# A change to a kernel

A Trainium2 kernel in Tile. Each change is traced through the code before it is run; then its result is given, and at the end why.

## The inputs

From the reference program:

~~~python
D_MODEL = 1024
BATCH = 1
SEQ = 1024
DEPTH = 1
HEAD_DIM = 64
DIL_PAIRS = ((128, 1), (512, 4), (2048, 16))
N_DIL_GROUPS = len(DIL_PAIRS)
HEADS_PER_DIL_GROUP = 4
N_DIL_HEADS = N_DIL_GROUPS * HEADS_PER_DIL_GROUP
DIL_WIDTH = N_DIL_HEADS * HEAD_DIM
DIL_OUT_WIDTH = HEADS_PER_DIL_GROUP * HEAD_DIM
N_FOX_HEADS = 8
FOX_WIDTH = N_FOX_HEADS * HEAD_DIM
FOX_BLOCK = 128
N_BRANCHES = 2
D_FF = -(-8 * D_MODEL // (3 * 256)) * 256
RMS_EPS = 1e-6
NEG_INF = -1e30
ATTN_SCALE = HEAD_DIM ** -0.5
IN_COLS = 3 * DIL_WIDTH + 3 * FOX_WIDTH + N_FOX_HEADS + N_BRANCHES * D_MODEL
kernel_name = 'hybrid_dilated_fox_gated_block'
_drawn_inputs = setup_inputs
def setup_inputs(seed: int = 0) -> dict:
    key = jax.random.key(seed)
    ks = jax.random.split(key, 13)
    f32 = jnp.float32
    def dense(k, shape, fan_in, gain=1.0):
        return jax.random.normal(k, shape, f32) * (gain * fan_in ** -0.5)
    return {
        'x': jax.random.normal(ks[0], (BATCH, SEQ, D_MODEL), f32),
        'norm_mix_g': 1.0 + 0.01 * jax.random.normal(ks[1], (DEPTH, D_MODEL), f32),
        'w_in': dense(ks[2], (DEPTH, D_MODEL, IN_COLS), D_MODEL),
        'b_fgt': jax.random.uniform(ks[3], (DEPTH, N_FOX_HEADS), f32, 1.0, 4.0),
        'b_gate': 0.01 * jax.random.normal(ks[4], (DEPTH, N_BRANCHES * D_MODEL), f32),
        'w_dil_out': dense(ks[5], (DEPTH, DIL_OUT_WIDTH, D_MODEL), DIL_OUT_WIDTH),
        'w_fox_out': dense(ks[6], (DEPTH, FOX_WIDTH, D_MODEL), FOX_WIDTH),
        'w_out': dense(ks[7], (DEPTH, D_MODEL, D_MODEL), D_MODEL),
        'norm_ffn_g': 1.0 + 0.01 * jax.random.normal(ks[8], (DEPTH, D_MODEL), f32),
        'w_ffn_in': dense(ks[9], (DEPTH, D_MODEL, 2 * D_FF), D_MODEL),
        'w_ffn_down': dense(ks[10], (DEPTH, D_FF, D_MODEL), D_FF),
        'norm_final_g': 1.0 + 0.01 * jax.random.normal(ks[11], (D_MODEL,), f32),
    }
def setup_inputs(seed=0):
    import zlib
    import numpy as np
    out = dict(_drawn_inputs(seed))
    spreads = {}
    factors = {'norm_mix_g': 8.0, 'b_gate': 30.178, 'norm_ffn_g': 34.111, 'norm_final_g': 31.996}
    for name, (base, spread) in spreads.items():
        noise = np.random.default_rng([zlib.crc32(name.encode()), seed]).standard_normal(out[name].shape)
        drawn = base * np.exp(spread * noise) if base else spread * noise
        out[name] = __import__('jax').numpy.asarray(drawn.astype(out[name].dtype))
    for name, factor in factors.items():
        out[name] = (out[name] * factor).astype(out[name].dtype)
    return out
~~~

## The kernel

This version passes the check below. Parts that the changes do not touch are left out, as marked.

~~~python
from contextlib import ExitStack
import concourse.bass as bass
import concourse.tile as tile
from concourse import bass_isa, mybir
from concourse.masks import make_identity
from concourse._compat import with_exitstack
F32 = mybir.dt.float32
F32R = mybir.dt.float32r
I32 = mybir.dt.int32
AF = mybir.ActivationFunctionType
ALU = mybir.AluOpType
PSUM = bass.MemoryType.PSUM
P = 128
D = 1024
S = 1024
KT = D // P
NT = S // P
HALF = 512
DH = 64
SCALE = DH ** -0.5
EPS = 1e-6
DIL_W = 768
FOX_W = 512
# ... lines 24 to 26 left out
DFF = 2816
NFF = DFF // P
NEG = -1e30
BIG = 1e33
SLOPES = [2.0 ** (-8.0 * k / 12.0) for k in range(1, 13)]
class Pair:
    def __init__(self, hi, lo):
        self.hi, self.lo = hi, lo
    def __getitem__(self, idx):
        return Pair(self.hi[idx], self.lo[idx])
# ... lines 37 to 53 left out
):
# ... lines 55 to 57 left out
    def pool_of(name, bufs, side="left"):
        return tc.tile_pool(name=name, bufs=bufs, side=side, reuse_waits="tile")
    wpool = ctx.enter_context(tc.tile_pool(name="wpool", bufs=2))
    cpool = ctx.enter_context(tc.tile_pool(name="cpool", bufs=1))
    small = ctx.enter_context(tc.tile_pool(name="small", bufs=4))
    right = ctx.enter_context(tc.tile_pool(name="right", bufs=1, side="right")).tile([P, 152], F32, name="right")
# ... lines 64 to 69 left out
    psd = ctx.enter_context(tc.tile_pool(name="psd", bufs=6, space=PSUM))
    psf = ctx.enter_context(tc.tile_pool(name="psf", bufs=2, space=PSUM))
    dpool = ctx.enter_context(tc.tile_pool(name="dpool", bufs=1, space=bass.MemoryType.DRAM))
    o_dram = dpool.tile([6, P, S], F32, name="o_dram")
    uid = [0]
    def nm(s):
        uid[0] += 1
        return f"{s}_{uid[0]}"
    def pd():
        return psd.tile([P, HALF], F32, tag="d", name=nm("pd"))
    def split(hi, lo, src):
        last_hi[0] = nc.scalar.activation(out=hi, in_=src, func=AF.Copy)
        last_lo[0] = nc.vector.tensor_tensor(out=lo, in0=src, in1=hi.bitcast(F32), op=ALU.subtract)
        return last_lo[0]
    def mm3(psum, w, m, start, stop):
        nc.tensor.matmul(psum, w.hi, m.hi, start=start, stop=False)
        nc.tensor.matmul(psum, w.hi, m.lo, start=False, stop=False)
        last_mm[0] = nc.tensor.matmul(psum, w.lo, m.hi, start=False, stop=stop)
    last_mm, last_hi, last_lo, last_sq = [None], [None], [None], [None]
    last_w, s12_hi = [None], [None]
    def load_w(src, kt, n, tag="w", bufs=2, pool=None, chunk=None, rpool=None, rbufs=2, shared=0, between=None):
        pool = pool or wpool
        row = -(-n // P) * P
        hi = pool.tile([P, kt, row], F32R, tag=tag + "h", name=nm("wh"), bufs=bufs)
        lo = pool.tile([P, kt, row], F32R, tag=tag + "l", name=nm("wl"), bufs=bufs)
        chunk = chunk or n
        for c0 in range(0, n, chunk):
            cs = slice(c0, min(n, c0 + chunk))
            own = rpool and c0 >= shared
            raw = (rpool if own else wpool).tile([P, kt, cs.stop - c0], F32, tag="wr", name=nm("wr"),
                                                 bufs=rbufs if own else 2)
            last_w[0] = nc.sync.dma_start(out=raw[:], in_=src[:, cs].rearrange("(k p) c -> p k c", p=P))
            if between and 0 < c0 <= 2 * chunk:
                between(c0 // chunk)
            with tc.issue_after((last_hi, last_sq)[c0 // chunk - 1][0].ins) if between and 0 < c0 <= 2 * chunk \
                    else ExitStack():
                split(hi[:, :, cs], lo[:, :, cs], raw[:])
        return Pair(hi, lo)
    nc.scalar.preload_act_table_set("natural_log_exp_and_others")
    ident = cpool.tile([P, P], F32, name="ident")
    make_identity(nc, ident[:])
    ones = cpool.tile([P, P], F32, name="ones")
    epst = cpool.tile([P, 1], F32, name="epst")
    nc.gpsimd.memset(epst[:], EPS)
    def load_gain(pool, g):
        t = pool.tile([P, D], F32, tag="gain", name=nm("gain"), bufs=1)
        nc.scalar.dma_start(out=t[:], in_=g.broadcast_to([P, D]))
        return t
    def rstd(ss, by_sqrt):
        def tiny(n):
            return small.tile([P, 1], F32, tag=n, name=nm(n))
# ... lines 121 to 137 left out
    def norm_transpose(xt, gain, hT, col, pool, by_sqrt, bufs=2, also=None):
        hn = pool.tile([P, D], F32, tag="hn", name=nm("hn"), bufs=bufs)
        ss = small.tile([P, 1], F32, tag="ss", name=nm("ss"))
        last_sq[0] = nc.scalar.activation(out=hn[:], in_=xt, func=AF.Square, accum_out=ss[:])
        r = rstd(ss, by_sqrt)
        nc.vector.scalar_tensor_tensor(out=hn[:], in0=xt, scalar=r[:, 0:1], in1=gain[:],
                                       op0=ALU.mult, op1=ALU.mult)
        for k0 in range(0, KT, 4):
            pt = psf.tile([P, HALF], F32, tag="f", name=nm("pt"))
            for k in range(4):
                turned = nc.tensor.transpose(pt[:, k * P:(k + 1) * P], hn[:, (k0 + k) * P:(k0 + k + 1) * P],
                                             ident[:])
            transposes.append(turned.ins)
            p4 = pt[:].rearrange("p (k t) -> p k t", k=4)
            split(hT.hi[:, k0:k0 + 4, col:col + P], hT.lo[:, k0:k0 + 4, col:col + P], p4)
            if also:
                nc.scalar.activation(out=also[k0 // 4][:, :, col:col + P], in_=p4, func=AF.Copy)
    def projT1(w, h2, evac, hh, behind={}):
        pt = pd()
        for k in range(KT):
            with tc.issue_after(behind[k]) if k in behind else ExitStack():
                mm3(pt[:], w[:, k], h2[hh][:, k], k == 0, k == KT - 1)
        evac(hh, pt)
    def projT(w, h2, evac, kt=KT):
        pt = [pd(), pd()]
        for k in range(kt):
            for hh in range(2):
                m = h2[hh][:, k]
                nc.tensor.matmul(pt[hh][:], w.hi[:, k], m.hi, start=(k == 0), stop=False)
                nc.tensor.matmul(pt[hh][:], w.hi[:, k], m.lo, start=False, stop=False)
            for hh in range(2):
                m = h2[hh][:, k]
                nc.tensor.matmul(pt[hh][:], w.lo[:, k], m.hi, start=False, stop=(k == kt - 1))
        for hh in range(2):
            evac(hh, pt[hh])
    hT_t = hpool.tile([P, 2, KT, S], F32R, name="hT_t")
    hT_all = Pair(hT_t[:, 0], hT_t[:, 1])
    hT = [hT_all[:, :, hh * HALF:(hh + 1) * HALF] for hh in range(2)]
    g_dram = dpool.tile([2 * KT, P, S], F32, name="g_dram")
    fqk_dram = dpool.tile([2, 4, 2, P, S], F32, name="fqk_dram")
    vf_dram = dpool.tile([NT, P, FOX_W], F32, name="vf_dram")
    dqk_dram = dpool.tile([2, 3, 2, P, S], F32, name="dqk_dram")
    vd_dram = dpool.tile([3, NT, P, 256], F32, name="vd_dram")
    STR = ((1, 4, 8), (1, 8, 8))
    def view(t, r):
        return t.rearrange("p (i r) -> p r i", r=r)
    def residues(d, r, hh):
        n = HALF // r
        return d.rearrange("p (r i) -> p r i", r=r)[:, :, hh * n:(hh + 1) * n]
    def ahead(pool, c0, dst, dl=1, sc=1.0):
        pf = [psf.tile([P, HALF], F32, tag="f", name=nm("pf")) for _ in range(2)]
        w = load_w(w_in[:, c0:c0 + P], KT, P)
        for hh in range(2):
            for k in range(KT):
                mm3(pf[hh][:], w[:, k], hT[hh][:, k], k == 0, k == KT - 1)
        n = HALF // dl
        for hh in range(2):
            st = pool.tile([P, dl, n], F32, tag="fst", name=nm("fst"), bufs=2)
            nc.scalar.activation(out=st[:], in_=view(pf[hh][:], dl), func=AF.Copy, scale=sc)
            nc.scalar.dma_start(out=residues(dst, dl, hh), in_=st[:])
    def dil_cols(u, g, a):
        return a * DIL_W + g * 256 + u * P
    TWOS = [[(0, g, a) for g in range(2)] for a in range(2)] + [[(0, 2, a), (1, 0, a)] for a in range(2)]
    TWOS.append([(1, g, 0) for g in (1, 2)])
    BESIDE = [(1, g, 1) for g in (1, 2)]
    B11, B21 = hT[0][:, :4], hT[0][:, 4:]
    B12, B22 = hT[1][:, :4], hT[1][:, 4:]
    def raw_w(src, pool=None):
        t = (pool or wpool).tile([P, KT, P], F32, tag="wr", name=nm("wr"), bufs=2)
        last_w[0] = nc.sync.dma_start(out=t[:], in_=src.rearrange("(k p) c -> p k c", p=P))
        return t
    def pair_of(raw):
        w = Pair(*[wpool.tile([P, KT, P], F32R, tag="w" + n, name=nm("w" + n), bufs=2) for n in "hl"])
        split(w.hi[:], w.lo[:], raw)
        return w
    def reserve(pool, *places):
        for tag, shape, dtype, bufs in places:
            for _ in range(bufs):
                pool.tile([P] + shape, dtype, tag=tag, name=nm(tag), bufs=bufs)
    def left_side(pool, rg, ru, bufs, a22_bufs=2, first=False):
        def pair(k, tag, bufs):
            return Pair(*[pool.tile([P, k, P], F32R, tag=tag + n, name=nm("w" + n), bufs=bufs) for n in "hl"])
        def fill(w, raw):
            split(w.hi[:], w.lo[:], raw)
            return w
        g1, g2, u1, u2 = rg[:, :4], rg[:, 4:], ru[:, :4], ru[:, 4:]
        S34, A22 = pair(KT, "s34", 1), pair(4, "a22", a22_bufs)
        with tc.issue_after(s12_hi[0].ins) if s12_hi[0] else ExitStack():
            A1 = pair_of(rg[:])
        s12 = pool.tile([P, KT, P], F32, tag="s", name=nm("s12"), bufs=2)
# ... lines 228 to 231 left out
        s34 = pool.tile([P, KT, P], F32, tag="s", name=nm("s34"), bufs=2)
        nc.gpsimd.tensor_tensor(out=s34[:, :4], in0=g1, in1=u1, op=ALU.subtract)
        nc.gpsimd.tensor_tensor(out=s34[:, 4:], in0=g2, in1=s12[:, 4:], op=ALU.subtract)
        with tc.issue_after(s12_hi[0].ins) if first else ExitStack():
            return A1, S12, fill(S34, s34[:]), fill(A22, u2)
    def prod(bank, a, b, first=False):
        for k in range(4):
            w, m = a[:, k], b[:, k]
            for n, (p, q) in enumerate(((w.hi, m.hi), (w.hi, m.lo), (w.lo, m.hi))):
                last_mm[0] = nc.tensor.matmul(bank[:], p, q, start=first and k == 0 and n == 0,
                                              stop=k == 3 and n == 2, skip_group_check=True)
    def projections(pool, T, c, dst, dls, sc, hl=False, first=False):
        T1, T2, T3, T4 = T
        def put(i, hh, op):
            st = pool.tile([P, dls[i], HALF // dls[i]], F32, tag="qo", name=nm("qo"), bufs=4)
            op(st[:], dls[i])
            if hl:
                flat = st[:].rearrange("p r i -> p (r i)")
                hi = pool.tile([P, HALF], F32R, tag="qh", name=nm("qh"), bufs=2)
                split(hi[:], flat, flat)
                d = dst[i][:, :, hh * HALF:(hh + 1) * HALF]
                nc.scalar.dma_start(out=d[0], in_=hi[:].bitcast(F32))
                nc.gpsimd.dma_start(out=d[1], in_=flat)
            else:
                nc.gpsimd.dma_start(out=residues(dst[i], dls[i], hh), in_=st[:])
        cc, v2, v3 = [pool.tile([P, HALF], F32, tag=n, name=nm(n), bufs=1) for n in ("cc", "v2", "v3")]
        A1, S12, S34, A22 = left_side(pool, *[raw_w(w_in[:, c0:c0 + P]) for c0 in c], 1, 2, first)
        b1, b2, b3 = pd(), pd(), pd()
        def copy(out, bank, r=1):
            nc.scalar.activation(out=out, in_=view(bank[:], r), func=AF.Copy, scale=sc)
        def join(out, bank, other, r=1):
            p, q = view(bank[:], r), view(other[:], r)
            if sc == 1.0:
                nc.vector.tensor_tensor(out=out, in0=p, in1=q, op=ALU.add)
            else:
                nc.vector.scalar_tensor_tensor(out=out, in0=p, scalar=sc, in1=q, op0=ALU.mult, op1=ALU.add)
        flat = view(cc[:], 1), view(v2[:], 1), view(v3[:], 1)
        prod(b1, A1[:, :4], B11, True)
        with tc.issue_after(s12_hi[0].ins) if first else ExitStack():
            copy(flat[0], b1)
        prod(b2, S12[:, 4:], T2, True)
        join(flat[1], b2, cc)
        prod(b1, A1[:, 4:], B21)
        put(0, 0, lambda o, r: copy(o, b1, r))
        prod(b2, S34[:, :4], T3)
        join(flat[2], b2, cc)
        prod(b3, S12[:, :4], T1, True)
        put(1, 1, lambda o, r: join(o, b3, v3, r))
        prod(b2, A22, T4)
        put(1, 0, lambda o, r: join(o, b2, cc, r))
        prod(b3, S34[:, 4:], B22)
        put(0, 1, lambda o, r: join(o, b3, v2, r))
    LAG = 3
    merge_order = []
# ... lines 286 to 288 left out
    def finish(pool, po, den, o):
        dn = pool.tile([P, HALF], F32, tag="den", name=nm("den"), bufs=1)
        rn = pool.tile([P, HALF], F32, tag="rc", name=nm("rc"), bufs=1)
        nc.scalar.activation(out=rn[:], in_=den[:], func=AF.Ln)
        nc.scalar.activation(out=rn[:], in_=rn[:], func=AF.Exp, scale=-1.0)
        nc.vector.tensor_tensor(out=dn[:], in0=den[:], in1=rn[:], op=ALU.mult)
        nc.vector.scalar_tensor_tensor(out=dn[:], in0=dn[:], scalar=2.0, in1=rn[:],
                                       op0=ALU.subtract, op1=ALU.mult)
        nc.vector.scalar_tensor_tensor(out=o, in0=po[:], scalar=-1.0, in1=dn[:],
                                       op0=ALU.mult, op1=ALU.mult)
    def turns(ops):
        done = []
        for two in zip(*ops[::-1]):
            for o, a, b in two:
                def mm():
                    return nc.tensor.matmul(o, a, b, start=True, stop=True)
                if len(done) < 2:
                    done.append(mm())
                else:
                    with tc.issue_after(done[0].ins), tc.issue_after(done[1].ins):
                        mm()
    lf = cpool.tile([P, NT, 8], F32, name="lf")
    negc = cpool.tile([P, NT, 8], F32, name="negc")
    w0_ctx = pool_of("w0", 1, side="right")
    w0pool = w0_ctx.__enter__()
    def load_wv(w, cols):
        for c0, n, at in cols:
            raw = wpool.tile([P, KT, n], F32, tag="wr" if n == P else "wf", name=nm("wr"), bufs=2 if n == P else 1)
            nc.sync.dma_start(out=raw[:], in_=w_in[:, c0:c0 + n].rearrange("(k p) c -> p k c", p=P))
            last = split(w.hi[:, :, at:at + n], w.lo[:, :, at:at + n], raw[:])
        return last
    with pool_of("foxv", 2) as vpool:
        xts = []
        def load_x():
            i = len(xts)
            if i < NT:
                xts.append(vpool.tile([P, D], F32, tag="xt", name=nm("xt"), bufs=4))
                nc.sync.dma_start(out=xts[i][:], in_=x[i * P:(i + 1) * P, :])
        load_x()
        gain1 = vpool.tile([P, D], F32, tag="gain", name=nm("gain"), bufs=1)
# ... lines 329 to 331 left out
        bg = cpool.tile([P, 16], F32, name="bg")
        bf = cpool.tile([P, 8], F32, name="bf")
# ... lines 334 to 337 left out
        def dummies(n):
            for i in range(n):
                nc.tensor.matmul(warm[:, :P], ones[:], ones[:], start=True, stop=True)
        def first_tokens(n):
            if n == 1:
                load_x()
                norm_transpose(xts[0][:], gain1, hT[0], 0, vpool, False)
                dummies(6)
            else:
                with tc.issue_after(last_hi[0].ins):
                    norm_transpose(xts[1][:], gain1, hT[0], P, vpool, False)
        dummies(20)
        wv = load_w(w_in[:, FOX0 + 2 * FOX_W:FGT0], KT, FOX_W, tag="wv", bufs=1, pool=vpool,
                    chunk=P, rpool=vpool, rbufs=3, shared=2 * P, between=first_tokens)
        def values(i):
            hh, c = divmod(i * P, HALF)
            st = vpool.tile([P, FOX_W], F32, tag="vst", name=nm("vst"), bufs=2)
            n = 256 if i < 2 else FOX_W
            for c0 in range(0, FOX_W, n):
                pv = pd()
                for k in range(KT):
                    mm3(pv[:, :n], hT[hh][:, k, c:c + P], wv[:, k, c0:c0 + n], k == 0, k == KT - 1)
                nc.vector.tensor_copy(st[:, c0:c0 + n], pv[:, :n])
            nc.gpsimd.dma_start(out=vf_dram[i], in_=st[:])
        for i in range(NT):
            load_x()
            hh, c = divmod(i * P, HALF)
            if i > 1:
                norm_transpose(xts[i][:], gain1, hT[hh], c, vpool, False)
            if i == NT - 3:
                w0 = Pair(*[w0pool.tile([P, KT, 264], F32R, name=nm("w0"), bufs=1) for _ in range(2)])
                with tc.issue_after(last_hi[0].ins):
                    load_wv(w0, [(2 * DIL_W, 128, 0), (2 * DIL_W + 128, 128, 128), (FGT0, 8, 256)])
            if i > 0:
# ... lines 372 to 375 left out
    def place(n, name, dtype=F32R):
        return tpool.tile([P, 2 * S], dtype, tag=f"T{n}", name=name, bufs=1)
    T = [Pair(*[place(2 * n + i, nm("tT"))[:].rearrange("p (k c) -> p k c", k=4) for i in range(2)]) for n in range(4)]
    T1, T2, T3, T4 = T
    def form(k0):
        ks = slice(k0, k0 + 2)
        f1, f2, f3, f4 = [wpool.tile([P, 2, HALF], F32, tag=t, name=nm("f"), bufs=2)
                          for t in ("wh", "wh", "wl", "wl")]
        def vec(out, p, q, op=ALU.subtract):
            nc.vector.tensor_tensor(out=out[:], in0=p[:], in1=q[:], op=op)
        def back(out, b):
            vec(out, b.hi[:, ks].bitcast(F32), b.lo[:, ks].bitcast(F32), ALU.add)
        def keep(t, f):
            split(t.hi[:, ks], t.lo[:, ks], f[:])
# ... lines 390 to 401 left out
    def decay():
        tmp = psf.tile([P, HALF], F32, tag="f", name=nm("decay"))
        u, t1 = tmp[:, :64], tmp[:, 64:128]
        tot = wpool.tile([P, NT, 8], F32, tag="wf", name=nm("wf"), bufs=1)[:]
# ... lines 406 to 420 left out
    def sums(tot, z):
        pc = pd()
        with tc.issue_after(last_mm[0].ins):
            nc.tensor.matmul(pc[:, 0:64], upto, z, start=True, stop=True)
            nc.tensor.matmul(pc[:, 64:128], ones[:], z, start=True, stop=True)
        nc.vector.tensor_copy(tot, pc[:, 64:128].rearrange("p (a b) -> p a b", a=NT))
        for i in range(1, NT - 1):
# ... lines 428 to 433 left out
    with pool_of("dilv", 1) as vpool:
        sts = [vpool.tile([P, 512], F32, name=nm("vst"), bufs=1) for _ in range(2)]
        w12 = Pair(*[vpool.tile([P, KT, 512], F32R, name=nm("wv"), bufs=1) for _ in range(2)])
        last = load_wv(w12, [(2 * DIL_W + 256 + i * P, P, i * P) for i in range(4)])
        for g0, w, n in ((0, w0, 264), (1, w12, 512)):
            if g0:
                chain = decay()
            for tt in range(NT):
                pv = pd()
                for k in range(KT):
                    mm3(pv[:, :n], hT_all[:, k, tt * P:(tt + 1) * P], w[:, k, :n], k == 0, k == KT - 1)
                if g0 and tt == NT - 2:
                    sums(*chain)
                st = sts[tt % 2]
# ... lines 448 to 452 left out
                else:
                    nc.scalar.dma_start(out=vd_dram[1:3, tt].rearrange("g p c -> p g c"),
                                        in_=st[:].rearrange("p (g c) -> p g c", g=2))
        with tc.issue_after(last.ins):
            form(0)
            form(2)
    w0_ctx.__exit__(None, None, None)
    with pool_of("proj", 1) as upool:
        reserve(upool, ("qh", [HALF], F32R, 2), *[("a22" + n, [4, P], F32R, 2) for n in "hl"],
                *[(t, [HALF], F32, 1) for t in ("cc", "v2", "v3")], ("qo", [HALF], F32, 4),
                *[("s34" + n, [KT, P], F32R, 1) for n in "hl"], ("pad", [HALF], F32, 1))
        for pr in range(0, 4, 2):
            for a in range(2):
                c0 = FOX0 + a * FOX_W + pr * P
                projections(upool, T, (c0, c0 + P), [fqk_dram[a, pr + i] for i in range(2)], (1, 1),
                            (SCALE, 1.0)[a], True, pr + a == 0)
        for two in TWOS:
            projections(upool, T, [dil_cols(*t) for t in two], [dqk_dram[t] for t in two],
                        [STR[a][g] for u, g, a in two], (SCALE, 1.0)[two[0][2]])
    def quarter(t, i, n=S):
        return t[:, i * n:(i + 1) * n]
# ... lines 474 to 477 left out
    def maxima(b):
        return [quarter(mx, 2 * b + e, HALF) for e in range(2)]
    f_ctx = pool_of("beside", 1, "right")
    fpool = f_ctx.__enter__()
    with pool_of("attention", 1) as apool:
        R0 = apool.tile([P, 256], F32, name="R0", bufs=1)
        R1 = apool.tile([P, 2, 256], F32, name="R1", bufs=1)
        R2 = apool.tile([P, P], F32, name="R2", bufs=1)
# ... lines 486 to 508 left out
        def fox_qk(pr):
            eng = nc.gpsimd if pr == 0 else nc.scalar
            def low(e):
                eng.dma_start(out=ql[e][:DH].bitcast(F32), in_=fqk_dram[0, pr, 1, half[e], :])
            for e in range(2):
                q, k = [fqk_dram[a, pr, :, half[e], :] for a in range(2)]
                for to, src in ((kx, k), (qx, (q[0], q[0]))):
                    for i in range(2):
                        eng.dma_start(out=to[e][half[i]].bitcast(F32), in_=src[i])
                if pr:
                    low(e)
# ... lines 520 to 522 left out
        def fox_scores(pool, h, b):
# ... lines 524 to 527 left out
            L = pool.tile([P, off[nj]], F32, tag=f"L{b}", name=nm("L"), bufs=2)
            Mx = maxima(b)[e]
            for j in range(nj):
# ... lines 531 to 533 left out
                kj = kx[e][:, j * P:(j + 1) * P]
                nc.tensor.matmul(pt[:, HALF - n:], kj, qx[e][:, qs], start=True, stop=False)
                nc.tensor.matmul(pt[:, HALF - n:], kj, ql[e][:, qs], start=False, stop=True)
                Lj = L[:, off[j]:off[j + 1]]
                c0 = HALF - width[j]
# ... lines 539 to 551 left out
        def fox_exp(sc, b):
# ... lines 553 to 567 left out
            for j in range(1, nj):
                c0 = HALF - width[j]
                if j == 1 and c0:
                    nc.vector.tensor_copy(Mx[:, :c0], L[:, :c0])
                prev = L[:, c0:HALF] if j == 1 else Mx[:, c0:]
                nc.vector.tensor_tensor(out=Mx[:, c0:], in0=prev, in1=L[:, off[j]:off[j + 1]], op=ALU.add)
        def fox_values(pool, scs, pr, b):
# ... lines 575 to 578 left out
            for j in range(nj - 1, -1, -1):
                for e in (1, 0):
                    L, _, width, off = scs[e]
                    nc.tensor.matmul(po[half[e], HALF - width[j]:], vf[j // 4][:, j % 4, pr, e], L[:, off[j]:off[j + 1]],
                                     start=(j == nj - 1), stop=(j == 0), skip_group_check=True)
            for e in (1, 0):
                nc.tensor.matmul(den[half[e], :], ones[:, :64], scs[e][1], start=True, stop=True)
            o = pool.tile([P, HALF], F32, tag="o", name=nm("o"), bufs=2)
            finish(pool, po, den, o[:])
# ... lines 588 to 603 left out
        for u, g, a in BESIDE:
            ahead(fpool, dil_cols(u, g, a), dqk_dram[u, g, a], STR[a][g], (SCALE, 1.0)[a])
        vd, last_pv = [None, None, None], [None]
        def load_vd(g):
            src = vd_dram[g].rearrange("t p c -> p t c") if g == 0 else \
                vd_dram[g].rearrange("t p c -> (t p) c").rearrange("(i r) c -> i r c", r=8)
            nc.gpsimd.dma_start(out=vd[g].rearrange("p t a b d -> p t (a b d)"), in_=src)
        def dil_qk(u):
            qk = [[None, None] for _ in range(3)]
            for g in range(3):
                for a in range(2):
                    qk[g][a] = (kx, qx, ql)[g][a].bitcast(F32).rearrange("p (r i) -> p r i", r=STR[a][g])
                    nc.scalar.dma_start(out=qk[g][a].rearrange("p r i -> p (r i)"), in_=dqk_dram[u, g, a])
            return qk
        def dil_scores(pool, qk, u, b, between=None):
            L0, L2, L1 = [ring[n][2 * b:2 * b + 2] for n in ("L0", "L2", "L1")]
            Mx = maxima(b)
            def rows(g, a, e):
                return qk[g][a][half[e]]
            for jj in range(2):
                pts = [pd(), pd()]
                ms = [P if j < NT - 1 else 64 for j in range(4 * jj, 4 * jj + 4)]
                turns([[(pts[e][:, i * P:i * P + m], rows(0, 1, e)[:, 0, j * P:(j + 1) * P],
                         rows(0, 0, e)[:, 0, j * P + b:j * P + 2 * m:2])
                        for i, (j, m) in enumerate(zip(range(4 * jj, NT), ms))] for e in range(2)])
                for e in range(2):
                    for a, m, w in ((0, 4, P),) if jj == 0 else ((0, 3, P), (3, 1, 64)):
                        nc.vector.scalar_tensor_tensor(
                            out=L0[e][:, 4 * jj + a:4 * jj + a + m, :w], scalar=-SLOPES[2 * u + e],
                            in0=R0[:, b:2 * w:2].unsqueeze(1).broadcast_to([P, m, w]),
                            in1=pts[e][:, a * P:a * P + m * w].rearrange("p (a c) -> p a c", a=m),
                            op0=ALU.mult, op1=ALU.add)
            if between:
                between()
            pts = [pd(), pd()]
            turns([[(pts[e][:, i * P:(i + 1) * P], rows(2, 1, e)[:, b + 2 * i], rows(2, 0, e)[:, b + 2 * i])
                    for i in range(4)] for e in range(2)])
            for e in range(2):
                nc.vector.scalar_tensor_tensor(
                    out=L2[e][:], in0=R2[:].unsqueeze(1).broadcast_to([P, 4, P]), scalar=-SLOPES[8 + 2 * u + e],
                    in1=pts[e][:].rearrange("p (a c) -> p a c", a=4), op0=ALU.mult, op1=ALU.add)
            for r2 in range(2):
                r = b + 2 * r2
                pts = [pd(), pd()]
                turns([[(pts[e][:, kb * 256:kb * 256 + 256], rows(1, 1, e)[:, r + 4 * kb], rows(1, 0, e)[:, r])
                        for kb in range(2)] for e in range(2)])
                for e in range(2):
                    nc.vector.scalar_tensor_tensor(
                        out=L1[e][:, r2], in0=R1[:], scalar=-4.0 * SLOPES[4 + 2 * u + e],
                        in1=pts[e][:].rearrange("p (k i) -> p k i", k=2), op0=ALU.mult, op1=ALU.add)
            scs = list(zip(L0, L1, L2, Mx))
            for sc in scs:
# ... lines 656 to 658 left out
        def by_query(Mx):
            return (Mx.rearrange("p (a c) -> p a c", a=NT), Mx.rearrange("p (i r) -> p r i", r=2),
                    Mx.rearrange("p (m c) -> p c m", c=4))
        def over_keys(sc, op):
            L0, L1, L2, Mx = sc
            M0, M1, M2 = by_query(Mx)
            nc.vector.tensor_copy(M0[:, 0], L0[:, 0, :64])
            nc.vector.tensor_tensor(out=M0[:, 1:], in0=L0[:, 1:, :64], in1=L0[:, :NT - 1, 64:], op=op)
            nc.vector.tensor_tensor(out=M2, in0=M2, in1=L2[:], op=op)
            for kb in range(2):
                nc.vector.tensor_tensor(out=M1, in0=M1, in1=L1[:, :, kb], op=op)
# ... lines 670 to 683 left out
        def dil_values(pool, scs, u, b):
# ... lines 685 to 688 left out
            for e in (1, 0):
# ... lines 690 to 694 left out
                for j in range(NT):
                    m = P if j < NT - 1 else 64
                    one.append((p0[:, j * 64:j * 64 + m], 0, j, L0[:, j, :m]))
                todo.append(one)
            n = len(todo[0])
            for i in range(n):
                for e, one in zip((1, 0), todo):
                    dst, g, tt, src = one[i]
                    last_pv[0] = nc.tensor.matmul(dst, vd[g][:, tt, u, e], src, start=(i == 0), stop=(i == n - 1),
                                                  skip_group_check=True)
            def normalise():
                den = pd()
                for e in (1, 0):
                    nc.tensor.matmul(den[half[e], :], ones[:, :64], scs[e][3], start=True, stop=True)
                o = pool.tile([P, HALF], F32, tag="o", name=nm("o"), bufs=2)
                finish(pool, po, den, o[:])
                nc.gpsimd.dma_start(out=o_dram[u, :, b * HALF:(b + 1) * HALF], in_=o[:])
            return normalise
        ring = {"L0": [apool.tile([P, NT, P], F32, tag="L0", name=nm("L0"), bufs=2) for _ in range(2)],
                "L1": [quarter(dl1, i).rearrange("p (a b c) -> p a b c", a=2, b=2) for i in range(2)],
                "L2": [quarter(dl2, i, HALF).rearrange("p (a b) -> p a b", a=4) for i in range(4)]}
        def over():
            return apool.tile([P, 3 * S], F32, tag="L1", name=nm("over"), bufs=2)
# ... lines 718 to 739 left out
    for i, (br, dt) in enumerate(merge_order):
        n = br * KT + dt
        with tc.issue_after(last_pv[0].ins) if i == 2 * KT - 1 else ExitStack():
            ahead(fpool, GATE0 + n * P, g_dram[n])
    with pool_of("gates", 2) as mpool:
        def land():
            return mpool.tile([P, S], F32, tag="land", name=nm("land"), bufs=4)
        ohl = {}
        def load_o(br, c0, n):
            o = Pair(mpool.tile([P, n, S], F32R, name=nm("oh"), bufs=1),
                     mpool.tile([P, n, S], F32R, name=nm("ol"), bufs=1))
            for c in range(n):
                raw = land()
                nc.gpsimd.dma_start(out=raw[:], in_=o_dram[c0 + c])
                if br == 0:
                    split(*[t[:, c].rearrange("p (i b) -> p b i", b=2) for t in (o.hi, o.lo)],
                          raw[:].rearrange("p (b i) -> p b i", b=2))
                else:
                    split(o.hi[:, c], o.lo[:, c], raw[:])
            ohl[br] = o
        def merge(br, dt):
# ... lines 761 to 764 left out
            if br == 1:
                ms[dt] = mpool.tile([P, S], F32, tag="m", name=nm("m"), bufs=LAG + 2)
            def evac(hh, pt):
                hs = slice(hh * HALF, (hh + 1) * HALF)
                m, g = ms[dt][:, hs], gt[:, hs]
                if br == 1:
                    nc.vector.tensor_tensor(out=m, in0=pt[:], in1=g, op=ALU.mult)
                else:
                    nc.vector.tensor_tensor(out=g, in0=pt[:], in1=g, op=ALU.mult)
                    nc.vector.tensor_tensor(out=m, in0=m, in1=g, op=ALU.add)
                    split(hT[hh].hi[:, dt], hT[hh].lo[:, dt], m)
            wsrc, kt = ((w_dil_out, 2), (w_fox_out, 4))[br]
            w = load_w(wsrc[:, dt * P:(dt + 1) * P], kt, P)
            projT(w, [ohl[br][:, :, hh * HALF:(hh + 1) * HALF] for hh in range(2)], evac, kt)
        load_o(1, 2, 4)
        ms = {}
        for n, (br, dt) in enumerate(merge_order):
            merge(br, dt)
            if n == 0:
                load_o(0, 0, 2)
    f_ctx.__exit__(None, None, None)
    TWO_ROWS = [(j, j + 1) for j in range(2, NFF - 4, 2)]
    left_dram = dpool.tile([len(TWO_ROWS), 7, P, HALF], F32, name="left_dram")
    right_dram = dpool.tile([len(TWO_ROWS), 4, P, HALF], F32, name="right_dram")
    def rows_of(d):
        return d.rearrange("n p c -> p n c")
    x1_dram = dpool.tile([NT, P, D], F32, name="x1_dram")
    k_ctx = pool_of("keep", 1, side="right")
    f1 = k_ctx.__enter__().tile([P, 4, HALF], F32, name="f1")
    x_ctx = pool_of("xpool", 1, side="right")
    xpool = x_ctx.__enter__()
    f3 = xpool.tile([P, 4, HALF], F32, name="f3")
    x1 = {n: xpool.tile([P, 2, D], F32, name=nm("x1")) for n in (3, 0, 1, 2)}
    f2, f4 = [x1[n][:].rearrange("p t (k c) -> p (t k) c", k=2) for n in range(2)]
    blocks = [(f1[:], f3[:]), (f2, f4)]
    def x_rows(n):
        last_w[0] = nc.sync.dma_start(out=x1[n][:], in_=x[2 * n * P:2 * (n + 1) * P, :].rearrange("(t p) d -> p t d", p=P))
    with pool_of("wout", 2) as mpool:
        gain2 = load_gain(mpool, norm_ffn_g)
        def right_side(n):
            r = mpool.tile([P, 2, 2, HALF], F32, tag="r", name=nm("r"), bufs=3)
            j = TWO_ROWS[n][0]
            last_w[0] = nc.sync.dma_start(out=r[:].rearrange("p n b c -> p n (b c)"),
                              in_=w_ffn_down[j * P:(j + 2) * P, :].rearrange("(n p) c -> p n c", p=P))
            b11, b12, b21, b22 = [r[:, i, b] for i in range(2) for b in range(2)]
            for out, p, q in ((b11, b12, b11), (b12, b22, b12), (b22, b22, b11), (b21, b22, b21)):
                nc.gpsimd.tensor_tensor(out=out, in0=p, in1=q, op=ALU.subtract)
            nc.gpsimd.dma_start(out=rows_of(right_dram[n]), in_=r[:].rearrange("p n b c -> p (n b) c"))
        def sides(a, b):
            for n in range(a, b):
                with tc.issue_after(last_w[0].ins):
                    right_side(n)
        for c0 in range(0, D, HALF):
            ws = []
            def load_out(k):
                src = w_out[k * P:(k + 2) * P, c0:c0 + HALF]
                ws.append(load_w(src, 2, HALF) if k < 4 else load_w(src, 2, HALF, tag="wo", pool=mpool))
            for hh in range(2):
                pts = [pd() for _ in range(4)]
                def mms(t, k):
                    mm3(pts[t][:], hT[hh][:, k, t * P:(t + 1) * P], ws[k // 2][:, k % 2], k == 0, k == KT - 1)
                def take(t):
                    xt = x1[2 * hh + t // 2][:, t % 2]
                    xs = xt[:, c0:c0 + HALF]
                    nc.vector.tensor_tensor(out=xs, in0=pts[t][:], in1=xs, op=ALU.add)
                    if c0 > 0:
                        nc.scalar.dma_start(out=x1_dram[4 * hh + t], in_=xt)
                        norm_transpose(xt, gain2, hT[hh], t * P, mpool, True, 4, blocks[hh])
                if hh == 0 and c0 == 0:
                    for k in range(KT):
                        if k % 2 == 0:
                            load_out(k)
                            if k < 6:
                                with tc.issue_after(last_w[0].ins):
                                    x_rows(k // 2)
                        for t in range(4):
                            mms(t, k)
                    sides(0, 3)
                    with tc.issue_after(last_w[0].ins):
                        x_rows(3)
                    for t in range(4):
                        take(t)
                    continue
                if hh == 0:
                    for k in range(0, KT, 2):
                        load_out(k)
                        if k == 2:
                            sides(3, 5)
                    sides(5, len(TWO_ROWS))
                for t in range(4):
                    for k in range(KT):
                        with tc.issue_after(last_mm[0].ins) if k == 0 else ExitStack():
                            mms(t, k)
                    take(t)
    a_dram = dpool.tile([NFF, P, S], F32, name="a_dram")
    t_ctx = pool_of("comb", 1)
    tT = t_ctx.__enter__().tile([P, 2, 3, 4, HALF], F32R, name="tT")
    T2, T3, T4 = [Pair(tT[:, 0, i], tT[:, 1, i]) for i in range(3)]
    T1 = B12
    def from_bank(out, bank, other, op=ALU.add):
        return nc.vector.tensor_tensor(out=out, in0=bank[:], in1=other[:], op=op)
    PLAIN = 2
    def raws(j):
        return [raw_w(w_ffn_in[:, c:c + P], (wpool, rpool)[j % 2]) for c in (j * P, DFF + j * P)]
    with pool_of("first", 2) as fpool:
        reserve(fpool, ("pad", [3 * S], F32, 1))
        def weight(c):
            return load_w(w_ffn_in[:, c:c + P], KT, P)
        def plain(j, wg):
            a = fpool.tile([P, S], F32, tag="a", name=nm("a"), bufs=2)
            sg = [a[:, hh * HALF:(hh + 1) * HALF] for hh in range(2)]
            def evac_g(hh, pt):
                nc.scalar.activation(out=sg[hh], in_=pt[:], func=AF.Sigmoid)
                nc.vector.tensor_tensor(out=sg[hh], in0=pt[:], in1=sg[hh], op=ALU.mult)
            def evac_u(hh, pt):
                nc.vector.tensor_tensor(out=sg[hh], in0=pt[:], in1=sg[hh], op=ALU.mult)
            wu = weight(DFF + j * P)
            if j == PLAIN - 1:
                odd = raws(PLAIN + 1)
            if j == 0:
                for hh in range(2):
                    projT1(wg, hT, evac_g, hh, dict(zip((2, 4, 6, 7), transposes[-6:-2])) if hh == 0 else {})
                    projT1(wu, hT, evac_u, hh, dict(zip((2, 4), transposes[-2:])) if hh == 0 else {})
            else:
                projT(wg, hT, evac_g)
                projT(wu, hT, evac_u)
            if j < PLAIN - 1:
                nc.sync.dma_start(out=a_dram[j], in_=a[:])
                return None
            with tc.issue_after(last_w[0].ins):
                nc.sync.dma_start(out=a_dram[j], in_=a[:])
            return odd
        def vec(out, p, q):
            return nc.vector.tensor_tensor(out=out, in0=p, in1=q, op=ALU.subtract)
        plain(0, weight(0))
        vec(f1[:], f2, f1[:])
        vec(f2, f4, f2)
        split(T3.hi, T3.lo, f2)
        vec(f4, f4, f1[:])
        wg = weight((PLAIN - 1) * P)
        with tc.issue_after(last_hi[0].ins), tc.issue_after(last_lo[0].ins):
            split(T2.hi, T2.lo, f4)
            vec(f3[:], f3[:], f4)
        split(T4.hi, T4.lo, f3[:])
        x_ctx.__exit__(None, None, None)
        r_ctx = pool_of("odd", 2, side="right")
        rpool = r_ctx.__enter__()
        odd = plain(PLAIN - 1, wg)
        split(T1.hi, T1.lo, f1[:])
    with pool_of("up", 1) as fpool:
        reserve(fpool, ("s", [KT, P], F32, 2), *[("s34" + n, [KT, P], F32R, 1) for n in "hl"],
                *[("a22" + n, [4, P], F32R, 1) for n in "hl"],
                *[(n, [HALF], F32, 1) for n in ("c1", "v2", "v3", "sg1")], ("a", [S], F32, 2))
        def tmp(n):
            return fpool.tile([P, HALF], F32, tag=n, name=nm(n), bufs=1)
        def up(j, todo, half):
            A1, S12, S34, A22 = left_side(fpool, *(odd if j == PLAIN + 1 else raws(j)), 2, 1)
            b1, b2, b3 = pd(), pd(), psf.tile([P, HALF], F32, tag="f", name=nm("pf"))
            a = fpool.tile([P, S], F32, tag="a", name=nm("a"), bufs=2)
            a1, a2 = a[:, :HALF], a[:, HALF:]
            c1, v2, v3, sg1 = [tmp(n) for n in ("c1", "v2", "v3", "sg1")]
            prod(b1, A1[:, :4], B11, True)
            with tc.issue_after(s12_hi[0].ins) if j == PLAIN else ExitStack():
                nc.scalar.activation(out=c1[:], in_=b1[:], func=AF.Copy)
            prod(b2, S12[:, 4:], T2, True)
            vi = from_bank(v2[:], b2, c1)
            if todo:
                with tc.issue_after(vi.ins):
                    left_rows(*todo, 1)
            prod(b1, A1[:, 4:], B21)
            nc.scalar.activation(out=sg1[:], in_=b1[:], func=AF.Sigmoid)
            gi = from_bank(sg1[:], b1, sg1, ALU.mult)
            if todo:
                with tc.issue_after(gi.ins):
                    left_rows(*todo, 2)
            prod(b2, S34[:, :4], T3)
            from_bank(v3[:], b2, c1)
            prod(b3, S12[:, :4], T1, True)
            ai = from_bank(a2, b3, v3)
            if half:
                with tc.issue_after(ai.ins):
                    left_rows(None, half, None, 0)
            prod(b2, A22, T4)
            from_bank(a1, b2, c1)
            nc.gpsimd.tensor_tensor(out=a1, in0=a1, in1=sg1[:], op=ALU.mult)
            prod(b3, S34[:, 4:], B22)
            gt2, sg2 = tmp("v3"), tmp("sg1")
            from_bank(gt2[:], b3, v2)
            nc.scalar.activation(out=sg2[:], in_=gt2[:], func=AF.Sigmoid)
            nc.gpsimd.tensor_tensor(out=sg2[:], in0=gt2[:], in1=sg2[:], op=ALU.mult)
            nc.gpsimd.tensor_tensor(out=a2, in0=a2, in1=sg2[:], op=ALU.mult)
            return a[:].rearrange("p (b c) -> p b c", b=2)
        def left_rows(n, p, q, part):
            if part == 0:
                ops = [(2, p[:, 0], p[:, 1], ALU.subtract)]
            elif part == 1:
                ops = [(0, p[:, 1], q[:, 1], ALU.add)]
            else:
                ops = [(1, f1[:, 0], p[:, 0], ALU.subtract), (3, q[:, 0], f1[:, 1], ALU.subtract)]
            for i, x_, y_, op in ops:
                nc.vector.tensor_tensor(out=f1[:, i], in0=x_, in1=y_, op=op)
            if part == 2:
                nc.gpsimd.dma_start(out=rows_of(left_dram[n, 3:7]), in_=f1[:])
        todo, one = None, None
        for j in range(PLAIN, NFF):
            n, second = divmod(j - 2, 2)
            a = up(j, todo, one if second and n < len(TWO_ROWS) else None)
            todo = None
            if n >= len(TWO_ROWS):
# ... lines 974 to 984 left out
    with pool_of("down", 1) as fpool, pool_of("early", 1, side="right") as epool:
        def rows(pool, *ts):
            for t in ts:
                acc[t] = pool.tile([P, D], F32, tag=f"acc{t}", name=nm("acc"), bufs=1)
        acc = [None] * NT
        rows(epool, 0, 1)
        rows(fpool, 2, 3, 4, 5)
        reserve(fpool, *[("o" + n, [2, HALF], F32R, 12) for n in "hl"], ("os", [2, HALF], F32, 2),
                ("xf", [D], F32, 3), ("gain", [D], F32, 1))
        rows(fpool, 6, 7)
        reserve(fpool, ("or", [2, HALF], F32, 5))
        fpool.tile([P, 2, HALF], F32, tag="or", name=nm("raw"), bufs=5)
        def operand(raw):
            w = Pair(*[fpool.tile([P, 2, HALF], F32R, tag="o" + n, name=nm("o" + n), bufs=12) for n in "hl"])
            split(w.hi[:], w.lo[:], raw)
            return w
        turn = [0]
        def raw_rows():
            places = [(epool, "oe", 2)] * 2 + [(fpool, "os", 2)] * 2 + [(fpool, "or", 5)] * 5
            pool, tag, bufs = places[turn[0] % 9]
            turn[0] += 1
            return pool.tile([P, 2, HALF], F32, tag=tag, name=nm("raw"), bufs=bufs)
        def whole(j):
            both = []
            for src in (a_dram[j], w_ffn_down[j * P:(j + 1) * P, :]):
                if j == 0:
                    both.append(load_w(src, 1, D)[:, 0])
                    continue
                raw = raw_rows()[:].rearrange("p b c -> p (b c)")
                nc.sync.dma_start(out=raw, in_=src)
                w = operand(raw.rearrange("p (b c) -> p b c", b=2))
                both.append(Pair(*[t[:].rearrange("p b c -> p (b c)") for t in (w.hi, w.lo)]))
            return both
        def plain_rows(js, evac):
            both = [whole(j) for j in js]
            for t in range(NT):
                for ch in range(2):
                    pt = pd()
                    for n, (a, w) in enumerate(both):
                        mm3(pt[:], a[:, t * P:(t + 1) * P], w[:, ch * HALF:(ch + 1) * HALF],
                            n == 0, n == len(both) - 1)
                    evac(t, ch, acc[t][:, ch * HALF:(ch + 1) * HALF], pt)
        emptied = [[], []]
        def first_rows(t, ch, out, pt):
            if ch == 0:
                emptied[0].append(nc.scalar.activation(out=out, in_=pt[:], func=AF.Copy))
            else:
                emptied[1].append(nc.vector.tensor_copy(out, pt[:]))
        last_add = [None]
        def add(out, bank, op=ALU.add):
            return nc.vector.tensor_tensor(out=out, in0=out, in1=bank[:], op=op)
        plain_rows([0], first_rows)
        last_xr = [None]
        def residual(t):
            xr = fpool.tile([P, D], F32, tag="xf", name=nm("xr"), bufs=3)
            last_xr[0] = nc.gpsimd.dma_start(out=xr[:], in_=x1_dram[t])
            nc.vector.tensor_tensor(out=acc[t][:], in0=acc[t][:], in1=xr[:], op=ALU.add)
        def product(left, right, banks, each=None):
            new = banks is None
            banks = banks or [pd() for _ in range(NT // 2)]
            last = len(TWO_ROWS) - 1
            for n, two in enumerate(TWO_ROWS):
                raw = raw_rows()
                nc.sync.dma_start(out=raw[:, 0], in_=left_dram[n, left])
                if isinstance(right, tuple):
                    j, b = two[right[0]], right[1]
                    src = w_ffn_down[j * P:(j + 1) * P, b * HALF:(b + 1) * HALF]
                else:
                    src = right_dram[n, right]
                nc.sync.dma_start(out=raw[:, 1], in_=src)
                after = [q[min(2 * n + 1, NT - 1)].ins for q in emptied]
                if n >= 3 and last_add[0]:
                    after[1] = last_add[0].ins
                with tc.issue_after(after[0]), tc.issue_after(after[1]):
                    w = operand(raw[:])
                for t, bank in enumerate(banks):
                    l, r = w[:, 0, t * P:(t + 1) * P], w[:, 1]
                    for i, (p, q) in enumerate(((l.hi, r.hi), (l.hi, r.lo), (l.lo, r.hi))):
                        nc.tensor.matmul(bank[:], p, q, start=new and n == 0 and i == 0, stop=n == last and i == 2,
                                         skip_group_check=True)
                if each:
                    each(n)
            return banks
        def into(banks, *blocks, op=ALU.add):
            for t, bank in enumerate(banks):
                for th, ch in blocks:
                    last_add[0] = add(acc[th * NT // 2 + t][:, ch * HALF:(ch + 1) * HALF], bank, op)
        A11, A12, A22, S1, S2, S3, S4 = range(7)
# ... lines 1073 to 1084 left out
        gainf = fpool.tile([P, D], F32, tag="gain", name=nm("gain"), bufs=1)
        with tc.issue_after(last_xr[0].ins):
            nc.gpsimd.dma_start(out=gainf[:], in_=norm_final_g.unsqueeze(0).broadcast_to([P, D]))
        parts = {}
        def last_rows(t, ch, out, pt):
            add(out, pt)
            if ch == 0:
                parts["xf"] = fpool.tile([P, D], F32, tag="xf", name=nm("xf"), bufs=3)
            xf = parts["xf"]
            sq = parts[ch] = small.tile([P, 1], F32, tag="sq", name=nm("sq"))
# ... lines 1095 to 1097 left out
            ss = small.tile([P, 1], F32, tag="ss", name=nm("ss"))
            nc.vector.tensor_tensor(out=ss[:], in0=parts[0][:], in1=parts[1][:], op=ALU.add)
            nc.vector.tensor_tensor(out=xf[:], in0=acc[t][:], in1=gainf[:], op=ALU.mult)
            r = rstd(ss, True)
            for c in range(2):
                cs = slice(c * HALF, (c + 1) * HALF)
# ... lines 1104 to 1109 left out
        def out_rows(t):
            return out[t * P:(t + 1) * P, :]
        plain_rows([1, *range(NFF - 4, NFF)], last_rows)
_INS = ['x', 'norm_mix_g', 'w_in', 'b_fgt', 'b_gate', 'w_dil_out', 'w_fox_out', 'w_out',
        'norm_ffn_g', 'w_ffn_in', 'w_ffn_down', 'norm_final_g']
_OUTS = [((1, 1024, 1024), 'float32')]
def kernel(**inputs):
# ... lines 1117 to 1123 left out
    for name in _INS:
        a = _np.ascontiguousarray(inputs[name])
        arrays[f"in_{name}_dram"] = a
        args.append(nc.dram_tensor(f"in_{name}_dram", a.shape, _mybir.dt.from_np(a.dtype), kind="ExternalInput").ap())
    for i, (shape, dtype) in enumerate(_OUTS):
        dt = _mybir.dt.from_np(_np.dtype(dtype))
        args.append(nc.dram_tensor(f"out_{i}_dram", shape, dt, kind="ExternalOutput").ap())
    with _tile.TileContext(nc, schedule_with_timeline_sim=True) as tc:
        layer_kernel(tc, *args)
    r = _run(nc, [arrays], core_ids=[0])
# ... lines 1134 to 1136 left out
~~~

## The check

Each version is built for the chip and then run in the instruction-level simulator with its race detector on. The run must end, and the outputs must be finite and agree with the reference within bounds. A version can fail by a data race, a semaphore race, a deadlock, NaN or inf, wrong values, a read of memory that it has not written, or a refusal by the build. The simulator fills memory that was never written with NaN and refuses most reads of bytes that still belong to an earlier tile. Tile gives a tile its slot at its first write; tiles of one tag take their slots in the order in which the code first writes them, while other ready work may be reordered; a deadlock over slots is found when the kernel is built.

## Change 1, to the kernel above

~~~diff
--- before.py
+++ after.py
@@ -814,22 +814,24 @@
             for n in range(a, b):
                 with tc.issue_after(last_w[0].ins):
                     right_side(n)
+        left = []
         for c0 in range(0, D, HALF):
             ws = []
             def load_out(k):
                 src = w_out[k * P:(k + 2) * P, c0:c0 + HALF]
-                ws.append(load_w(src, 2, HALF) if k < 4 else load_w(src, 2, HALF, tag="wo", pool=mpool))
+                ws.append(load_w(src, 2, HALF) if k < 4 else
+                          load_w(src, 2, HALF, tag="wo", pool=mpool, rpool=mpool if c0 else None))
             for hh in range(2):
                 pts = [pd() for _ in range(4)]
                 def mms(t, k):
                     mm3(pts[t][:], hT[hh][:, k, t * P:(t + 1) * P], ws[k // 2][:, k % 2], k == 0, k == KT - 1)
-                def take(t):
+                def take(t, hh=hh, pts=pts, c0=c0):
                     xt = x1[2 * hh + t // 2][:, t % 2]
                     xs = xt[:, c0:c0 + HALF]
                     nc.vector.tensor_tensor(out=xs, in0=pts[t][:], in1=xs, op=ALU.add)
                     if c0 > 0:
                         nc.scalar.dma_start(out=x1_dram[4 * hh + t], in_=xt)
-                        norm_transpose(xt, gain2, hT[hh], t * P, mpool, True, 4, blocks[hh])
+                        norm_transpose(xt, gain2, hT[hh], t * P, mpool, True, 2, blocks[hh])
                 if hh == 0 and c0 == 0:
                     for k in range(KT):
                         if k % 2 == 0:
@@ -851,11 +853,16 @@
                         if k == 2:
                             sides(3, 5)
                     sides(5, len(TWO_ROWS))
+                    with tc.issue_after(last_lo[0].ins):
+                        left[0](3)
                 for t in range(4):
                     for k in range(KT):
                         with tc.issue_after(last_mm[0].ins) if k == 0 else ExitStack():
                             mms(t, k)
-                    take(t)
+                    if c0 == 0 and t == 3:
+                        left.append(take)
+                    else:
+                        take(t)
     a_dram = dpool.tile([NFF, P, S], F32, name="a_dram")
     t_ctx = pool_of("comb", 1)
     tT = t_ctx.__enter__().tile([P, 2, 3, 4, HALF], F32R, name="tT")
@@ -912,9 +919,9 @@
         odd = plain(PLAIN - 1, wg)
         split(T1.hi, T1.lo, f1[:])
     with pool_of("up", 1) as fpool:
-        reserve(fpool, ("s", [KT, P], F32, 2), *[("s34" + n, [KT, P], F32R, 1) for n in "hl"],
-                *[("a22" + n, [4, P], F32R, 1) for n in "hl"],
-                *[(n, [HALF], F32, 1) for n in ("c1", "v2", "v3", "sg1")], ("a", [S], F32, 2))
+        reserve(fpool, ("s", [KT, P], F32, 2), *[(n, [HALF], F32, 1) for n in ("c1", "v2")], ("a", [S], F32, 2),
+                *[("s34" + n, [KT, P], F32R, 1) for n in "hl"], *[("a22" + n, [4, P], F32R, 1) for n in "hl"],
+                *[(n, [HALF], F32, 1) for n in ("v3", "sg1")])
         def tmp(n):
             return fpool.tile([P, HALF], F32, tag=n, name=nm(n), bufs=1)
         def up(j, todo, half):
~~~

### Trace

1. Hunks in diff order.
- `left = []`: a new Python list before the `c0` loop.
- `load_out`: for `k >= 4`, `rpool=mpool if c0 else None`. In the second column half, the raw tiles of k=4 and k=6 go to tag "wr" of pool "wout", with 2 bufs.
- `take(t, hh=hh, pts=pts, c0=c0)`: values are bound at definition.
- `norm_transpose(..., 2, ...)`: tag "hn" of "wout" goes from 4 bufs to 2.
- After `sides(5, len(TWO_ROWS))` in the c0=512, hh=0 trip: `left[0](3)` under `issue_after(last_lo[0].ins)`.
- In the t loop, the c0=0, t=3 take is appended to `left` instead of being called.
- `reserve` of pool "up": same tags and counts, new order.

2. Loop order by hand. The trip (c0=0, hh=0) runs its own branch and ends in `continue` after four takes, so it never meets the append. The trip (0, 1) runs `mms` and `take` for t=0,1,2, then `mms` for t=3, and appends. The trip (512, 0) enters `if hh == 0`, loads four weight pairs, traces the sides and calls `left[0](3)`. The trip (512, 1) has c0=512, so every take is called in place. The list therefore holds exactly one entry when `left[0]` is indexed, and it is called once.

3. Does the deferred call use the right values? By then the outer names read c0=512, hh=0, and `pts` is the new list of four. The defaults froze hh=1, the old `pts` and c0=0 when `def take` ran. It forms `x1[2 * 1 + 3 // 2]` = `x1[3][:, 1]`, columns 0:512, and adds `pts[3]` of trip (0, 1). `if c0 > 0` reads the frozen 0, so no early store or norm is made. Those are the same operands as before. Only the place in program order has moved.

4. Who reads `x1[3][:, 1]` next? `take(3)` of trip (512, 1) adds columns 512:1024, then `nc.scalar.dma_start(out=x1_dram[4 * hh + t], in_=xt)` and the Square of `norm_transpose` read all 1024 columns. Both are traced after the deferred add, so Tile sees a write before those reads and orders them. The input rows come from `x_rows(3)`, traced in trip (0, 0). No half of the row is missed.

5. PSUM slots: psd has 6 banks under tag "d". Trip (0, 0) takes four and trip (0, 1) takes four more, the last two after the first takes release theirs. The bank of the deferred tile stays live until its add. Trip (512, 0) creates four `pd()` tiles before the deferred call, but a slot is given at first write, and their first matmuls are traced after that call. Even if those matmuls run ahead, one held bank leaves five for four tiles. Could a matmul land on the held bank early? Its release depends on all accessors, and the deferred add is one of them, so the next tile in that bank waits for the add.

6. Can the `issue_after` edge close a cycle? `last_lo[0]` at that point is set by `split` in `load_w` for k=6, c0=512, because `right_side` calls no `split`. It is a VectorE subtract, and the deferred add is a VectorE add, so the edge is one queue order. The subtract needs its raw DMA, the ACT high part, and the "woh"/"wol" slots.

Those tags have 2 bufs, filled at c0=0 by k=4 and k=6. The c0=512 pair waits for the c0=0 readers, of which the last are `mms(3, 7)` of trip (0, 1). Those matmuls need banks freed by the takes of trip (0, 0), which precede the splits. They do not need the deferred add. The "w" pairs of k=0 and k=2 have the same last readers. The chain ends without returning to the add.

7. New raw tiles. In `load_w`, `own = rpool and c0 >= shared` uses the inner `c0`=0 and `shared=0`, so it is true when `rpool` is `mpool`. The tile is `[P, 2, 512]` F32 under "wr", bufs=2, and its first write is the SP DMA. Two loads (k=4, k=6) fill two slots and no third is asked for. The DMA writes the whole tile, `split` reads the whole tile, and Tile waits on the completion. For c0=0, `own` is None and the path is wpool as before. Does moving these tiles disturb the `wr` ring of wpool? That ring merely has two fewer users; each tile's release follows its own split.

8. Space in "wout": each raw slot is 2 × 512 × 4 = 4096 bytes per partition, so two add 8192. Each hn slot is 1024 × 4 = 4096, so going from four to two gives back 8192. The pool's total is unchanged.

9. hn with two slots. Token t=2 of a half writes hn by Square only after the readers of t=0, eight transposes, have finished. Those transposes need psf tag "f", 2 bufs, freed by `split` and the `also` copy of the same token. None of these needs a later token's hn.

Does the hT write clash? Column block `t * P` of `hT[hh]` is overwritten after `mms(t, ...)`, its last readers in this phase. `blocks[1]` are views of `x1[0]` and `x1[1]`, whose norms and stores are traced before trip (512, 1) writes them. Those relations did not change, and Tile tracks them.

10. `transposes[-6:-2]` and `[-2:]` in `plain(0)`: each norm call still appends two, so the last eight are t=0..3 of hh=1. The matmuls of `wg` at hh=0 follow the transposes of t=1 and t=2, and those of `wu` follow those of t=3. The hn of t=3 waits for transposes of t=1, and that of t=2 for those of t=0. Neither waits on a `plain(0)` matmul, since that reads `hT[0]` and writes other banks. There is no loop through PE order here.

11. The "up" reserve. Before: s 8 KiB, s34 8, a22 4, four of 2, a 8, that is 36 KiB. After: s 8, c1 and v2 4, a 8, s34 8, a22 4, v3 and sg1 4, again 36 KiB. Tags, shapes and bufs match what `up` and the printed part of `left_side` request. If the reservation order fixes the offsets, `a` now starts at 12 KiB, where "first" has its own `a` tiles behind the 12 KiB pad. The first write there waits for the SP stores of `a_dram`. Those stores need evacuations traced earlier and, for j=1, `last_w` loads traced earlier. Nothing in `up` feeds them. Lines inside `left_side` are left out, but the diff does not touch them.

12. Legality. The deferred add has one PSUM input and one SBUF input on VectorE, writing SBUF. The PSUM page of the Trainium skill allows at most one PSUM tensor input, which holds. The bank is not written by TensorE at the same time, because the add waits for the group's last matmul and the next tile waits for the add.

13. Weighing. No trip reads unwritten bytes, space is level, and each new wait ends at an earlier instruction. The riskiest new access is the late read of `pts[3]` after trip (512, 0) has made its tiles. It is closed by `def take(t, hh=hh, pts=pts, c0=c0)`. What remains is the builder's scheduling around hn and the reordered slots. The forecast is a pass.

Verdict before the run: it passes the check (chance of passing: 90 in 100).

### Result

The version passed the check.

## Why change 1 passed

A near version read memory that it had not written, or went out of bounds:

~~~text
RuntimeError: Attempt to read data for psum tensor pd_874_6286 (id: 312) accessed memory that's potentially conflicting with
  - pd_868_6181 (line 79, id: 306)
~~~

From that version to this one:

~~~diff
--- before.py
+++ after.py
@@ -826,5 +826,5 @@
                 def mms(t, k):
                     mm3(pts[t][:], hT[hh][:, k, t * P:(t + 1) * P], ws[k // 2][:, k % 2], k == 0, k == KT - 1)
-                def take(t):
+                def take(t, hh=hh, pts=pts, c0=c0):
                     xt = x1[2 * hh + t // 2][:, t % 2]
                     xs = xt[:, c0:c0 + HALF]
~~~

The change calls `left[0](3)` one trip after `take` was defined. Inside `take`, `hh`, `pts` and `c0` would otherwise be looked up when it runs. By then they are 0, the four new `pd()` tiles and 512. The line `def take(t, hh=hh, pts=pts, c0=c0):` binds them at definition, so the call adds the old `pts[3]` into `x1[3][:, 1]`, columns 0:512.

The near version differs only in that line. Its call reads `pts[3]` of trip (512, 0), whose first `mms` is traced later, so no matmul has written that tile when the add reads it.

The message names the pair: `pd_874_6286` is read while its bytes may belong to `pd_868_6181`. No `nm` call falls between the tile lists of trips (0, 1) and (512, 0), so the eight names are consecutive. With 874 the last of them, 868 is likely `pts[1]` of trip (0, 1). The message shows that both share a slot; the gap of six matches `bufs=6` of `psd`.

The deciding rule, late lookup against default arguments, is in the code; the message confirms its effect. In the kernel before the change `take` ran in its own trip, where the late names were still right.

On a chip. No chip run of this version is shown, and a pass in the simulator leaves that open.

The trace in hindsight. The forecast was right. Step 3 decided it: it worked out the late values 0, 512 and the new list, and named the defaults that prevent them; step 2's count of one append and one call supports it.

One sentence of step 6 is false: 'The "w" pairs of k=0 and k=2 have the same last readers.' Only the "wo" pair of k=6 ends at `mms(3, 7)`; the pairs of k=0 and k=2 end at `mms(3, 1)` and `mms(3, 3)`. Those come earlier, so the argument stands. Step 9 is also inexact where it says that the psf slots are freed by the copies "of the same token": a token's two `pt` tiles fill both slots, so the transposes of t=1 to 3 wait for the `split` and `also` copies of the token before, and these need no later hn either.

Step 11 rested partly on left-out lines of `left_side` and on an "If" about offsets. The pass settles, for the simulator, its doubts about deadlock, the two hn slots and the reserve order.

To carry over. When a call to a nested function moves into a later loop trip, list each outer name it reads, and check that each is bound at definition or still holds the intended tile and index when the call runs.
